# A change to a kernel

A Trainium2 kernel in Tile for eight cores. Each change is traced through the code before it is run; then its result is given, and at the end why.

## The inputs

From the reference program:

~~~python
D_MODEL = 2048
BATCH = 1
SEQ = 512
DEPTH = 1
CHUNK = 64
Q_BLOCK = 128
HEAD_DIM = 128
N_HEADS_DIFF = D_MODEL // 256
DIFF_QK_DIM = HEAD_DIM // 2
N_HEADS_FOX = D_MODEL // 256
WIDTH_DIFF = N_HEADS_DIFF * HEAD_DIM
WIDTH_FOX = N_HEADS_FOX * HEAD_DIM
D_IN_PROJ = 3 * WIDTH_DIFF + 3 * WIDTH_FOX + N_HEADS_FOX
D_FF = 4 * D_MODEL
EPS = 1e-6
OFF_QA = WIDTH_DIFF
OFF_KA = 2 * WIDTH_DIFF
OFF_VA = 3 * WIDTH_DIFF
OFF_QB = 3 * WIDTH_DIFF + WIDTH_FOX
OFF_KB = 3 * WIDTH_DIFF + 2 * WIDTH_FOX
OFF_VB = 3 * WIDTH_DIFF + 3 * WIDTH_FOX
kernel_name = "hybrid_diff_fox_gated_block"
_drawn_inputs = setup_float32
def setup_float32(seed: int = 0) -> dict:
    key = jax.random.key(0)
    ks = jax.random.split(key, 24)
    f32 = jnp.float32
    def dense(k, fan_in, fan_out):
        return jax.random.normal(k, (DEPTH, fan_in, fan_out), f32) * fan_in ** -0.5
    def gain(k, n):
        return 1.0 + 0.05 * jax.random.normal(k, (DEPTH, n), f32)
    def small(k, n, scale=0.01):
        return scale * jax.random.normal(k, (DEPTH, n), f32)
    return {
        "x": jax.random.normal(ks[0], (BATCH, SEQ, D_MODEL), f32),
        "norm_mix": gain(ks[1], D_MODEL),
        "w_in": dense(ks[2], D_MODEL, D_IN_PROJ),
        "b_forget": 2.0 + 0.5 * jax.random.normal(ks[3], (DEPTH, N_HEADS_FOX), f32),
        "qnorm_diff": gain(ks[4], DIFF_QK_DIM),
        "knorm_diff": gain(ks[5], DIFF_QK_DIM),
        "lambda_q1": small(ks[6], DIFF_QK_DIM, 0.1),
        "lambda_k1": small(ks[7], DIFF_QK_DIM, 0.1),
        "lambda_q2": small(ks[8], DIFF_QK_DIM, 0.1),
        "lambda_k2": small(ks[9], DIFF_QK_DIM, 0.1),
        "subln_diff": gain(ks[10], HEAD_DIM),
        "qnorm_fox": gain(ks[11], HEAD_DIM),
        "knorm_fox": gain(ks[12], HEAD_DIM),
        "w_branch_diff": dense(ks[13], WIDTH_DIFF, D_MODEL),
        "w_branch_fox": dense(ks[14], WIDTH_FOX, D_MODEL),
        "w_gate": dense(ks[15], D_MODEL, 2 * D_MODEL),
        "b_gate": small(ks[16], 2 * D_MODEL),
        "w_out": dense(ks[17], D_MODEL, D_MODEL),
        "norm_mlp": gain(ks[18], D_MODEL),
        "w_mlp_up": dense(ks[19], D_MODEL, D_FF),
        "w_mlp_down": dense(ks[20], D_FF, D_MODEL),
    }
def setup_float32(seed=0):
    import zlib
    import numpy as np
    out = dict(_drawn_inputs(seed))
    spreads = {}
    factors = {'qnorm_diff': 3.07,
     'lambda_q1': 132.872,
     'lambda_k2': 166.166,
     'qnorm_fox': 6.37,
     'knorm_fox': 7.322,
     'b_gate': 24.169,
     'lambda_k1': 4.879}
    for name, (base, spread) in spreads.items():
        noise = np.random.default_rng([zlib.crc32(name.encode()), seed]).standard_normal(out[name].shape)
        drawn = base * np.exp(spread * noise) if base else spread * noise
        out[name] = __import__('jax').numpy.asarray(drawn.astype(out[name].dtype))
    for name, factor in factors.items():
        out[name] = (out[name] * factor).astype(out[name].dtype)
    return out
def setup_inputs():
    return {k: jnp.asarray(v).astype(jnp.bfloat16) for k, v in setup_float32(0).items()}
~~~

## The kernel

This version passes the check below.

~~~python
import heapq
from concourse import mybir
import concourse.bass as bass
from concourse.masks import make_identity
ALL = [list(range(8))]
BF = mybir.dt.bfloat16
F32 = mybir.dt.float32
ALU = mybir.AluOpType
AF = mybir.ActivationFunctionType
AX = mybir.AxisListType
EPS = 1e-6
NEG = -1.0e30
SYNC = mybir.DependencyInfo(mybir.DependencyClass.Sync, mybir.DependencyReason.DATA)
def input_shard_spec():
    c = ("core_a", "core_b", "hbm")
    return {
        "x": (None, None, c),
        "norm_mix": (None, c),
        "norm_mlp": (None, c),
        "w_branch_diff": (None, None, c),
        "w_branch_fox": (None, None, c),
        "w_out": (None, None, c),
        "w_mlp_up": (None, None, c),
        "w_mlp_down": (None, c, None),
    }
class Pipe:
    def __init__(self):
        self.now = 0.0
        self.heap = []
        self.n = 0
        self.free = {"A": 0.0, "D": 0.0, "P": 0.0}
    def op(self, e, cost, t):
        self.free[e] = max(self.free[e], t) + cost
        return self.free[e] + 130
    def add(self, gen, ready=None):
        heapq.heappush(self.heap, (self.now if ready is None else ready, self.n, gen))
        self.n += 1
    def step(self, until=None):
        while self.heap and (until is None or self.heap[0][0] <= until):
            ready, _, gen = heapq.heappop(self.heap)
            self.now = max(self.now, ready)
            r = next(gen, None)
            if r is not None:
                self.now += r[0]
                self.add(gen, r[1])
    def mm(self, cost, fn):
        self.step(self.now)
        fn()
        self.now += cost
def kernel(tc, ins, outs):
    nc = tc.nc
    ET = mybir.EngineType
    with (
        tc.manual_schedule(engines={ET.PE, ET.DVE, ET.Activation, ET.Pool, ET.SP}),
        tc.sbuf_pool(name="big", bufs=1) as big,
        tc.sbuf_pool(name="cst", bufs=1) as cst,
        tc.sbuf_pool(name="wk", bufs=1) as wk,
        tc.psum_pool(name="ps", bufs=1) as ps,
    ):
        emit(tc, nc, ins, outs[0], big, cst, wk, ps)
def emit(tc, nc, ins, out, big, cst, wk, ps):
    V, A, P, T, S = nc.vector, nc.scalar, nc.gpsimd, nc.tensor, nc.sync
    def after(inst, earlier):
        tc.add_manual_dep(inst.ins, earlier.ins.name, SYNC, reason="load order")
    w_d = big.tile([128, 16, 385], BF, name="w_d", offset=0)
    w_f = big.tile([128, 16, 384], BF, name="w_f", offset=12320)
    wg = [big.tile([128, 16, 256], BF, name=f"wg{i}", offset=24608 + 8192 * i) for i in range(2)]
    hT = big.tile([128, 8, 2, 512], BF, name="hT", offset=40992)
    orv = [[big.tile([128, 8, 256], BF, name=f"orv{b}{h}", offset=57376 + 4096 * (2 * b + h)) for h in range(2)] for b in range(2)]
    mrv = [[big.tile([128, 8, 256], BF, name=f"mrv{h}{m}", offset=73760 + 4096 * (2 * h + m)) for m in range(2)] for h in range(2)]
    wb = big.tile([128, 16, 256], BF, name="wb", offset=90144)
    wo = big.tile([128, 16, 256], BF, name="wo", offset=98336)
    wu = big.tile([128, 16, 1024], BF, name="wu", offset=106528)
    def psa(nm):
        return ps.tile([128, 512], F32, name=nm, tag="a", bufs=4)
    def pstr(nm):
        return ps.tile([128, 1024], BF, name=nm, tag="tr", bufs=2)
    def pspv(nm):
        return ps.tile([128, 512], F32, name=nm, tag="pv", bufs=2)
    def gather(cc, sem, dst, src, pat="R p f -> S p R f"):
        inc = cc.remote_dma_broadcast_einops(dst, src, remote_sem=sem, repeat=pat)
        cc.wait_inc(sem, inc, acquire=[dst])
    xn = cst.tile([128, 4, 256], BF, name="xn")
    small = cst.tile([128, 2], BF, name="small")
    xsrc = ins["x"][0].rearrange("(t p) c -> p t c", p=128)
    A.dma_start(out=xn[:, 0:2, :], in_=xsrc[:, 0:2, :])
    A.dma_start(out=small[:], in_=ins["norm_mix"][0].rearrange("(k p) -> p k", p=128))
    A.dma_start(out=xn[:, 2:4, :], in_=xsrc[:, 2:4, :])
    pid = nc.sync.partition_id()
    pidv = nc.vector.partition_id()
    wgsrc = ins["w_gate"][0].rearrange("(k p) c -> p k c", p=128)
    def load_gate(b, k0, k1):
        return S.dma_start(out=wg[b][:, k0:k1, :], in_=wgsrc[:, k0:k1, bass.ds(pid * 256 + 2048 * b, 256)])
    load_gate(0, 0, 4)
    load_gate(0, 4, 8)
    wfl = ins["w_in"][0].rearrange("(k p) c -> p k c", p=128)
    ident = cst.tile([128, 128], BF, name="ident")
    make_identity(nc, ident[:])
    ssr = cst.tile([128, 8, 4], F32, name="ssr")
    c1 = tc.collective(
        replica_groups=ALL,
        shared_outs=[ssr[:], hT[:]] + [o[:] for b in orv for o in b] + [m[:] for h in mrv for m in h],
        sems=13,
    )
    cc = c1.__enter__()
    sems = list(cc.sems)
    ones = cst.tile([128, 128], F32, name="ones")
    P.memset(ones[:], 1.0)
    onesb = cst.tile([128, 128], BF, name="onesb")
    P.memset(onesb[:], 1.0)
    expo = cst.tile([128, 4], F32, name="expo")
    P.memset(expo[:], -0.5)
    E = cst.tile([128, 512], F32, name="E")
    P.iota(E[:], pattern=[[1, 512]], base=-384, channel_multiplier=-1, allow_small_or_imprecise_dtypes=True)
    g1 = cst.tile([128, 2], F32, name="g1")
    V.tensor_copy(out=g1[:], in_=small[:])
    warm = psa("warm")
    def warmup(n):
        for _ in range(n):
            T.matmul(warm[:, 0:128], lhsT=ident[:], rhs=ident[:], start=True, stop=True)
    warmup(12)
    xT = cst.tile([128, 2, 512], BF, name="xT")
    hs = [wk.tile([128, 2, 128], BF, name=f"hs{t}") for t in range(4)]
    ss = cst.tile([128, 4], F32, name="ss")
    junk = wk.tile([128, 256], F32, name="junk")
    pth = [ps.tile([128, 1024], BF, name=f"pth{t}", tag="tr" if t < 2 else "pv", bufs=2) for t in range(4)]
    hops = []
    for t in range(4):
        for k in range(2):
            T.transpose(pth[t][:, k * 128 : (k + 1) * 128], xn[:, t, k * 128 : (k + 1) * 128], ident[:])
        hops.append(V.tensor_tensor(out=hs[t][:], in0=pth[t][:, 0:256].rearrange("p (k f) -> p k f", k=2), in1=g1[:].unsqueeze(2).to_broadcast([128, 2, 128]), op=ALU.mult))
        sq_last = A.activation(out=junk[:], in_=xn[:, t, :], func=AF.Square, accum_out=ss[:, t : t + 1])
    wg0_last = load_gate(0, 8, 16)
    after(wg0_last, hops[0])
    for t in range(4):
        gather(cc, sems.pop(0), hT[:, :, :, t * 128 : (t + 1) * 128], hs[t][:], "R p k f -> S p R k f")
        if t == 0:
            gather(cc, sems.pop(0), ssr[:], ss[:])
    for t in range(4):
        V.tensor_copy(out=xT[:, :, t * 128 : (t + 1) * 128], in_=pth[t][:, 0:256].rearrange("p (k f) -> p k f", k=2))
    warmup(16)
    chain = []
    def load(o, i, depth=3):
        d = S.dma_start(out=o, in_=i)
        if len(chain) >= depth:
            after(d, chain[-depth])
        chain.append(d)
        return d
    sm2 = cst.tile([128, 12], BF, name="sm2")
    lamv = cst.tile([128, 4, 64], BF, name="lamv")
    def col(name):
        return ins[name][0].rearrange("(p o) -> p o", o=1)
    bgs = ins["b_gate"][0].rearrange("(b k p) -> p b k", p=128, b=2)
    little = []
    for b in range(2):
        little.append((sm2[:, 8 + 2 * b : 10 + 2 * b], lambda b=b: bgs[:, b, bass.ds(pid * 2, 2)]))
    little.append((sm2[:, 5:6], lambda: ins["b_forget"][:, bass.ds(pid, 1)].broadcast_to([128, 1])))
    for j, nm in ((0, "qnorm_diff"), (1, "knorm_diff")):
        little.append((sm2[0:64, j : j + 1], lambda nm=nm: col(nm)))
        little.append((sm2[64:128, j : j + 1], lambda nm=nm: col(nm)))
    for j, nm in ((2, "qnorm_fox"), (3, "knorm_fox"), (4, "subln_diff")):
        little.append((sm2[:, j : j + 1], lambda nm=nm: col(nm)))
    for j, nm in enumerate(("lambda_q1", "lambda_k1", "lambda_q2", "lambda_k2")):
        little.append((lamv[:, j, :], lambda nm=nm: ins[nm].broadcast_to([128, 64])))
    little.append((sm2[:, 6:8], lambda: ins["norm_mlp"][0].rearrange("(k p) -> p k", p=128)))
    for k0 in (0, 8):
        d = load_gate(1, k0, k0 + 8)
        after(d, wg0_last)
        chain.append(d)
    load(w_d[:, :, 384:385], wfl[:, :, bass.ds(pid + 6144, 1)])
    for k0 in range(0, 16, 4):
        for s in range(3):
            load(w_d[:, k0 : k0 + 4, s * 128 : (s + 1) * 128], wfl[:, k0 : k0 + 4, bass.ds(pid * 128 + 1024 * s, 128)], depth=5)
            if k0 + s < 3:
                o, i = little.pop(0)
                S.dma_start(out=o, in_=i())
    for o, i in little[:7]:
        S.dma_start(out=o, in_=i())
    del little[:7]
    for k0 in (0, 8):
        for s in range(3):
            if little:
                o, i = little.pop(0)
                S.dma_start(out=o, in_=i())
            load(w_f[:, k0 : k0 + 8, s * 128 : (s + 1) * 128], wfl[:, k0 : k0 + 8, bass.ds(pid * 128 + 3072 + 1024 * s, 128)])
    load(wb[:, 0:8, :], ins["w_branch_diff"][0].rearrange("(k p) c -> p k c", p=128))
    load(wb[:, 8:16, :], ins["w_branch_fox"][0].rearrange("(k p) c -> p k c", p=128))
    wosrc = ins["w_out"][0].rearrange("(k p) c -> p k c", p=128)
    for k0 in (0, 8):
        load(wo[:, k0 : k0 + 8, :], wosrc[:, k0 : k0 + 8, :])
    wusrc = ins["w_mlp_up"][0].rearrange("(k p) c -> p k c", p=128)
    def load_up(k0):
        return load(wu[:, k0 : k0 + 2, :], wusrc[:, k0 : k0 + 2, :], depth=2)
    for k0 in range(0, 16, 2):
        load_up(k0)
    M = cst.tile([128, 128], BF, name="M")
    P.memset(M[:], 0.0)
    P.affine_select(out=M[:], in_=M[:], pattern=[[-1, 128]], compare_op=ALU.is_ge, fill=NEG, base=0, channel_multiplier=1)
    U = cst.tile([128, 128], F32, name="U")
    P.memset(U[:], -1.0)
    P.affine_select(out=U[:], in_=U[:], pattern=[[1, 128]], compare_op=ALU.is_ge, fill=0.0, base=0, channel_multiplier=-1)
    sl8 = cst.tile([128, 8], F32, name="sl8")
    for h in range(8):
        P.memset(sl8[:, h : h + 1], 2.0 ** -(h + 1))
    nsl = cst.tile([128, 1], F32, name="nsl")
    V.tensor_copy(out=nsl[:], in_=sl8[:, bass.ds(pidv, 1)])
    A.activation(out=E[:], in_=E[:], func=AF.Abs, scale=nsl[:])
    V.tensor_scalar(out=E[:], in0=E[:], scalar1=-1.0, scalar2=None, op0=ALU.mult)
    V.memset(E[0:64, 448:512], NEG)
    vx = cst.tile([128, 4], F32, name="vx")
    V.tensor_reduce(out=vx[:], in_=ssr[:].rearrange("p r t -> p t r"), axis=AX.X, op=ALU.add)
    V.tensor_scalar(out=vx[:], in0=vx[:], scalar1=1.0 / 2048, scalar2=EPS, op0=ALU.mult, op1=ALU.add)
    r1 = cst.tile([128, 4], F32, name="r1")
    P.tensor_tensor(out=r1[:], in0=vx[:], in1=expo[:], op=ALU.pow)
    evx = cst.tile([128, 4], F32, name="evx")
    V.tensor_scalar(out=evx[:], in0=vx[:], scalar1=EPS, scalar2=None, op0=ALU.mult)
    rhb = cst.tile([128, 4], BF, name="rhb")
    V.tensor_copy(out=rhb[:], in_=r1[:])
    rlo = cst.tile([128, 4], F32, name="rlo")
    V.tensor_tensor(out=rlo[:], in0=r1[:], in1=rhb[:], op=ALU.subtract)
    rd = wk.tile([128, 2, 4, 128], BF, name="rd", tag="rd", bufs=1)
    for j, r in enumerate((rhb, rlo)):
        V.tensor_tensor(out=rd[:, j], in0=ident[:].unsqueeze(1).to_broadcast([128, 4, 128]), in1=r[:].unsqueeze(2).to_broadcast([128, 4, 128]), op=ALU.mult)
    R1 = cst.tile([128, 512], F32, name="R1")
    gz = [big.tile([128, 2, 2, 256], F32, name=f"gz{m}", offset=139296 + 4096 * m) for m in range(2)]
    def gate_evac(b, m, pg, h0=0, h1=2):
        pv, rv = (a[:].rearrange("p (h f) -> p h f", h=2)[:, h0:h1] for a in (pg, R1))
        V.tensor_tensor(out=gz[m][:, h0:h1, b, :], in0=pv, in1=rv, op=ALU.mult)
    pg = [psa(f"pgd{m}") for m in range(2)]
    for t in range(4):
        for k0, k1 in ((0, 8), (8, 16)) if t == 0 else ((0, 16),):
            for m in range(2):
                for k in range(k0, k1):
                    T.matmul(pg[m][:, t * 128 : (t + 1) * 128], lhsT=wg[0][:, k, m * 128 : (m + 1) * 128], rhs=hT[:, k // 2, k % 2, t * 128 : (t + 1) * 128], start=(k == 0), stop=(k == 15))
        if t == 2:
            pR = pspv("pR")
            for j in range(2):
                T.matmul(pR[:], lhsT=onesb[:], rhs=rd[:, j].rearrange("p t f -> p (t f)"), start=(j == 0), stop=(j == 1))
            A.copy(out=R1[:], in_=pR[:])
    for m in range(2):
        gate_evac(0, m, pg[m])
    def fox_gate(m, pgf, h0, h1):
        def one(k):
            c0, c1 = 256 * h0, 256 * h1
            T.matmul(pgf[:, c0:c1], lhsT=wg[1][:, k, m * 128 : (m + 1) * 128], rhs=hT[:, k // 2, k % 2, c0:c1], start=(k == 0), stop=(k == 15))
        return [(131 * (h1 - h0), lambda k=k: one(k)) for k in range(16)]
    def run(todo, n):
        for cost, fn in todo[:n]:
            pipe.mm(cost, fn)
        del todo[:n]
    pipe = Pipe()
    pgf = psa("pgf0")
    run(fox_gate(0, pgf, 0, 2), 16)
    gate_evac(1, 0, pgf)
    hb = cst.tile([128, 4], F32, name="hb")
    V.tensor_scalar(out=hb[:], in0=sm2[:, 8:12], scalar1=0.5, scalar2=None, op0=ALU.mult)
    def tanh(b, m):
        g = gz[m][:, :, b, :]
        A.activation(out=g, in_=g, func=AF.Tanh, bias=hb[:, 2 * b + m : 2 * b + m + 1], scale=0.5)
    for b, m in ((0, 0), (0, 1), (1, 0)):
        tanh(b, m)
    sf = cst.tile([128, 12], F32, name="sf")
    gq = cst.tile([128, 2], F32, name="gq")
    gsub = cst.tile([128, 1], F32, name="gsub")
    neglam = cst.tile([128, 1], F32, name="neglam")
    lsum = cst.tile([128, 2], F32, name="lsum")
    lexp = cst.tile([128, 2], F32, name="lexp")
    V.tensor_copy(out=sf[:, 5:6], in_=sm2[:, 5:6])
    def small_vectors():
        V.tensor_copy(out=sf[:, 0:5], in_=sm2[:, 0:5])
        V.tensor_scalar(out=gq[:, 0:1], in0=sf[:, 0:1], scalar1=sf[:, 1:2], scalar2=64.0**-0.5, op0=ALU.mult, op1=ALU.mult)
        V.tensor_scalar(out=gq[:, 1:2], in0=sf[:, 2:3], scalar1=sf[:, 3:4], scalar2=128.0**-0.5, op0=ALU.mult, op1=ALU.mult)
        V.tensor_scalar(out=gsub[:], in0=sf[:, 4:5], scalar1=0.8 * 128.0**0.5, scalar2=None, op0=ALU.mult)
        small_vec.append(1)
        yield 0, pipe.op("D", 500, pipe.now) + 1500
        ljunk = wk.tile([128, 64], F32, name="ljunk")
        for j in range(2):
            V.tensor_tensor_reduce(out=ljunk[:], in0=lamv[:, 2 * j, :], in1=lamv[:, 2 * j + 1, :], scale=1.0, scalar=0.0, op0=ALU.mult, op1=ALU.add, accum_out=lsum[:, j : j + 1])
        A.activation(out=lexp[:], in_=lsum[:], func=AF.Exp)
        V.tensor_scalar(out=neglam[:], in0=lexp[:, 1:2], scalar1=lexp[:, 0:1], scalar2=-0.2, op0=ALU.subtract, op1=ALU.add)
        V.tensor_copy(out=sf[:, 6:8], in_=sm2[:, 6:8])
        small_done.append(1)
        yield 0, pipe.op("D", 700, pipe.now)
    small_done, small_vec = [], []
    kT = [cst.tile([128, 512], BF, name=f"kT{b}") for b in range(2)]
    vv = [[cst.tile([128, 128], BF, name=f"v{b}{t}") for t in range(4)] for b in range(2)]
    os_ = [[cst.tile([128, 256], BF, name=f"os{b}{h}") for h in range(2)] for b in range(2)]
    cb = cst.tile([128, 512], F32, name="cb")
    osem = {(b, h): sems.pop(0) for b in range(2) for h in range(2)}
    def softmax(lg, bias, n, p, s):
        nl = wk.tile([128, 512], F32, name="nl", bufs=3)
        nm = wk.tile([128, 1], F32, name="nm", bufs=4)
        V.tensor_tensor_reduce(out=nl[:, 0:n], in0=lg, in1=bias, scale=-1.0, scalar=3.0e38, op0=ALU.add, op1=ALU.min, accum_out=nm[:])
        A.activation(out=p, in_=nl[:, 0:n], func=AF.Exp, bias=nm[:], scale=-1.0, accum_out=s)
    y = cst.tile([128, 4], F32, name="y")
    cb_done = []
    o_left = {(b, h): 2 for b in range(2) for h in range(2)}
    pv = [1] * 2
    def forget():
        ya = wk.tile([128, 4], F32, name="ya")
        ydum = wk.tile([128, 4], F32, name="ydum")
        A.activation(out=ya[:], in_=y[:], func=AF.Abs)
        A.activation(out=ya[:], in_=ya[:], func=AF.Exp, scale=-1.0)
        A.activation(out=ya[:], in_=ya[:], func=AF.Ln, bias=1.0)
        A.activation(out=ydum[:], in_=y[:], func=AF.Tanh)
        lf = wk.tile([128, 4], F32, name="lf")
        V.scalar_tensor_tensor(out=lf[:], in0=y[:], scalar=0.0, in1=ya[:], op0=ALU.min, op1=ALU.subtract)
        nx = wk.tile([128, 4], F32, name="nx")
        V.memset(nx[:, 0:1], 0.0)
        for t in range(1, 4):
            V.tensor_tensor(out=nx[:, t : t + 1], in0=nx[:, t - 1 : t], in1=lf[:, t - 1 : t], op=ALU.subtract)
        ul = wk.tile([128, 512], F32, name="ul", tag="rd", bufs=1)
        for t in range(4):
            P.tensor_scalar(out=ul[:, t * 128 : (t + 1) * 128], in0=U[:], scalar1=lf[:, t : t + 1], scalar2=nx[:, t : t + 1], op0=ALU.mult, op1=ALU.add)
        x = pipe.op("A", 1600, pipe.op("A", 200, pipe.now))
        x = pipe.op("P", 1600, pipe.op("D", 700, x))
        pipe.free["A"] += 1280
        yield 0, x + 80
        while not pv:
            yield 0, pipe.now + 200
        pc = pspv("pcum")
        T.matmul(pc[:], lhsT=ones[:], rhs=ul[:], start=True, stop=True)
        A.copy(out=cb[:], in_=pc[:])
        pipe.op("A", 480, pipe.now + 1200)
        cb_done.append(1)
        yield 1050, pipe.now
    def attention(b, t, pq):
        n = (t + 1) * 128
        ns, w = (4, 64) if b == 0 else (2, 128)
        sq = wk.tile([128, 4 * 65], F32, name="sq", bufs=4)
        sqv = sq[:, 0 : ns * (w + 1)].rearrange("p (s w) -> p s w", s=ns)
        P.tensor_copy(out=sqv[:, :, w], in_=evx[:, t : t + 1].to_broadcast([128, ns]))
        yield 0, 0
        A.activation(out=sqv[:, :, 0:w], in_=pq[:, 0:256].rearrange("p (s w) -> p s w", s=ns), func=AF.Square, scale=float(w) ** -0.5)
        A.activation(out=vv[b][t][:], in_=pq[:, 256:384], func=AF.Copy, scale=r1[:, t : t + 1])
        if b == 0:
            A.activation(out=y[:, t : t + 1], in_=pq[:, 384:385], func=AF.Identity, scale=r1[:, t : t + 1], bias=sf[:, 5:6])
        s4 = wk.tile([128, 4], F32, name="s4", bufs=6)
        V.tensor_reduce(out=s4[:, 0:ns], in_=sqv, axis=AX.X, op=ALU.add)
        rs = wk.tile([128, 4], F32, name="rs", bufs=6)
        P.tensor_tensor(out=rs[:, 0:ns], in0=s4[:, 0:ns], in1=expo[:, 0:ns], op=ALU.pow)
        x = pipe.op("A", 260, pipe.now + 190)
        pipe.op("A", 250, x)
        if b == 0:
            pipe.op("A", 100, pipe.now + 190)
        x = pipe.op("D", 340, x)
        yield 0, pipe.op("P", 350 + 160 * ns, x)
        qk = wk.tile([128, 256], BF, name="qk", bufs=3)
        V.tensor_tensor(out=qk[:].rearrange("p (s w) -> p s w", s=ns), in0=pq[:, 0:256].rearrange("p (s w) -> p s w", s=ns), in1=rs[:, 0:ns].unsqueeze(2).to_broadcast([128, ns, w]), op=ALU.mult)
        yield 0, pipe.op("D", 340, pipe.now) + 80
        while not small_vec:
            yield 0, pipe.now + 200
        pt = pstr(f"ptq{b}{t}")
        for j in range(2):
            T.transpose(pt[:, j * 128 : (j + 1) * 128], qk[:, j * 128 : (j + 1) * 128], ident[:])
        qT = wk.tile([128, 128], BF, name="qT", bufs=3)
        V.tensor_scalar(out=qT[:], in0=pt[:, 0:128], scalar1=gq[:, b : b + 1], scalar2=None, op0=ALU.mult)
        A.copy(out=kT[b][:, t * 128 : (t + 1) * 128], in_=pt[:, 128:256])
        x = pipe.now + 330
        yield 130, max(pipe.op("D", 190, x), pipe.op("A", 160, x)) + 80
        while b == 1 and not cb_done:
            yield 0, pipe.now + 300
        s = wk.tile([128, 2], F32, name="s", bufs=6)
        rc = wk.tile([128, 2], F32, name="rc", bufs=6)
        if b == 0:
            p = wk.tile([128, 2, 512], BF, name="p", bufs=3)
            l0 = psa(f"lg{t}")
            l1 = ps.tile([128, 512], F32, name=f"lh{t}", tag="tr", bufs=2) if t > 1 else psa(f"lh{t}")
            lgs = [l0[:, 0:n], l1[:, 0:n]]
            for i, lg in enumerate(lgs):
                T.matmul(lg, lhsT=qT[64 * i : 64 * i + 64, :], rhs=kT[0][64 * i : 64 * i + 64, 0:n], start=True, stop=True)
            for i, lg in enumerate(lgs):
                softmax(lg, E[:, 384 - 128 * t : 512], n, p[:, i, 0:n], s[:, i : i + 1])
            x = pipe.now
            for i in range(2):
                x = max(x, pipe.now + (i + 1) * n / 1.95) + 190
                x = pipe.op("D", 90 + 1.04 * n, x)
                x2 = pipe.op("A", 280 + 0.83 * n, x)
                x = pipe.now
            yield 2 * n / 1.95, x2
            while not small_done:
                yield 0, pipe.now + 200
            V.reciprocal(out=rc[:, 1:2], in_=s[:, 1:2])
            c = wk.tile([128, 1], F32, name="c", bufs=6)
            V.tensor_scalar(out=c[:], in0=rc[:, 1:2], scalar1=s[:, 0:1], scalar2=neglam[:], op0=ALU.mult, op1=ALU.mult)
            es = wk.tile([128, 1], F32, name="es", bufs=6)
            P.tensor_scalar(out=es[:], in0=s[:, 0:1], scalar1=s[:, 0:1], scalar2=128 * EPS, op0=ALU.mult, op1=ALU.mult)
            pc = wk.tile([128, 512], BF, name="pc", bufs=3)
            V.scalar_tensor_tensor(out=pc[:, 0:n], in0=p[:, 1, 0:n], scalar=c[:], in1=p[:, 0, 0:n], op0=ALU.mult, op1=ALU.add)
            yield 0, pipe.op("D", 530 + 1.04 * n, pipe.now) + 80
        else:
            pc = wk.tile([128, 512], BF, name="pf", bufs=2)
            lg = psa(f"lf{t}")
            T.matmul(lg[:, 0:n], lhsT=qT[:], rhs=kT[1][:, 0:n], start=True, stop=False)
            T.matmul(lg[:, n - 128 : n], lhsT=ident[:], rhs=M[:], start=False, stop=True)
            softmax(lg[:, 0:n], cb[:, 0:n], n, pc[:, 0:n], s[:, 0:1])
            x = pipe.op("A", 280 + 0.83 * n, pipe.op("D", 90 + 1.04 * n, pipe.now + n / 1.95 + 260))
            yield n / 1.95 + 66, x + 80
            V.reciprocal(out=rc[:, 0:1], in_=s[:, 0:1])
            pipe.op("D", 80, pipe.now)
        pt = pstr(f"ptp{b}{t}")
        for j in range(t + 1):
            T.transpose(pt[:, j * 128 : (j + 1) * 128], pc[:, j * 128 : (j + 1) * 128], ident[:])
        pT = wk.tile([128, 512], BF, name="pT", bufs=3)
        V.tensor_copy(out=pT[:, 0:n], in_=pt[:, 0:n])
        x = pipe.now + n / 1.95 + 190
        yield n / 1.95, pipe.op("D", 70 + 0.55 * n, x) + 80
        while not pv:
            yield 0, pipe.now + 200
        pv.pop()
        po = pspv(f"po{b}{t}")
        for j in range(t + 1):
            T.matmul(po[:, 0:128], lhsT=pT[:, j * 128 : (j + 1) * 128], rhs=vv[b][j][:], start=(j == 0), stop=(j == t))
        on = wk.tile([128, 128], BF, name="on", bufs=3)
        if b == 0:
            o2 = wk.tile([128, 128], F32, name="o2", bufs=2)
            so = wk.tile([128, 1], F32, name="so", bufs=6)
            A.activation(out=o2[:], in_=po[:, 0:128], func=AF.Square, accum_out=so[:])
            ro = wk.tile([128, 1], F32, name="ro", bufs=6)
            P.tensor_tensor(out=so[:], in0=so[:], in1=es[:], op=ALU.add)
            P.tensor_tensor(out=ro[:], in0=so[:], in1=expo[:, 0:1], op=ALU.pow)
            yield n / 1.95, pipe.op("P", 800, pipe.op("A", 340, pipe.now + n / 1.95 + 190))
            A.activation(out=on[:], in_=po[:, 0:128], func=AF.Copy, scale=ro[:])
            yield 0, pipe.op("A", 200, pipe.now) + 80
        else:
            A.activation(out=on[:], in_=po[:, 0:128], func=AF.Copy, scale=rc[:, 0:1])
            yield n / 1.95, pipe.op("A", 200, pipe.now + n / 1.95 + 190) + 80
        pv.append(1)
        pt = pstr(f"pto{b}{t}")
        T.transpose(pt[:, 0:128], on[:], ident[:])
        dst = os_[b][t // 2][:, (t % 2) * 128 : (t % 2) * 128 + 128]
        if b == 0:
            o_inst = A.activation(out=dst, in_=pt[:, 0:128], func=AF.Copy, scale=gsub[:])
        else:
            o_inst = V.tensor_copy(out=dst, in_=pt[:, 0:128])
        x = pipe.op("D" if b else "A", 190, pipe.now + 260)
        o_left[b, t // 2] -= 1
        if o_left[b, t // 2] == 0:
            pipe.op("P", 50, x)
            gather(cc, osem[b, t // 2], orv[b][t // 2][:], os_[b][t // 2][:])
        yield 66, pipe.now
    pgf = psa("pgf1")
    todo = fox_gate(1, pgf, 0, 1)
    for pair in range(2):
        pq = [psa(f"pqd{2 * pair + i}") for i in range(2)]
        gens = [attention(0, 2 * pair + i, pq[i]) for i in range(2)]
        for g in gens:
            next(g)
        for k in range(16):
            for i in range(2):
                t = 2 * pair + i
                pipe.mm(198, lambda: T.matmul(pq[i][:, 0:385], lhsT=hT[:, k // 2, k % 2, t * 128 : (t + 1) * 128], rhs=w_d[:, k, :], start=(k == 0), stop=(k == 15)))
            if k % 4 == 3 and k < 15:
                run(todo, 6)
        if pair == 0:
            gate_evac(1, 1, pgf, 0, 1)
            pipe.op("D", 350, pipe.now)
            pipe.add(small_vectors(), pipe.now + 1000)
        for i in range(2):
            pipe.add(gens[i])
        if pair == 1:
            pipe.add(forget(), pipe.now + 600)
    for t in range(4):
        pq = psa(f"pqf{t}")
        gen = attention(1, t, pq)
        next(gen)
        for k in range(16):
            pipe.mm(197, lambda: T.matmul(pq[:, 0:384], lhsT=hT[:, k // 2, k % 2, t * 128 : (t + 1) * 128], rhs=w_f[:, k, :], start=(k == 0), stop=(k == 15)))
        pipe.add(gen)
    pgf = psa("pgf1b")
    run(fox_gate(1, pgf, 1, 2), 16)
    gate_evac(1, 1, pgf, 1, 2)
    pipe.op("D", 350, pipe.now + 190)
    tanh(1, 1)
    pipe.op("A", 610, pipe.now + 900)
    ms = [[wk.tile([128, 256], BF, name=f"ms{h}{m}") for m in range(2)] for h in range(2)]
    pb = {}
    def branch(h, m, b):
        if b == 0:
            pb[h, m] = psa(f"pb{h}{m}")
        for k in range(8):
            pipe.mm(131, lambda: T.matmul(pb[h, m][:, b * 256 : (b + 1) * 256], lhsT=wb[:, 8 * b + k, m * 128 : (m + 1) * 128], rhs=orv[b][h][:, k, :], start=(k == 0), stop=(k == 7)))
    for h in range(2):
        for m in range(2):
            branch(h, m, 0)
    pipe.step()
    for h in range(2):
        for m in range(2):
            branch(h, m, 1)
            gm = big.tile([128, 512], F32, name=f"gm{h}{m}", offset=32800 + 2048 * m)
            V.scalar_tensor_tensor(out=gm[:], in0=gz[m][:, h, :, :].rearrange("p b f -> p (b f)"), scalar=1.0, in1=pb[h, m][:], op0=ALU.add, op1=ALU.mult)
            V.tensor_tensor(out=ms[h][m][:], in0=gm[:, 0:256], in1=gm[:, 256:512], op=ALU.add)
            gather(cc, sems.pop(0), mrv[h][m][:], ms[h][m][:])
    c1.__exit__(None, None, None)
    xrv = [[big.tile([128, 8, 256], BF, name=f"xrv{h}{m}", offset=40992 + 4096 * (2 * h + m)) for m in range(2)] for h in range(2)]
    ssr2 = cst.tile([128, 8, 4], F32, name="ssr2")
    c2 = tc.collective(replica_groups=ALL, shared_outs=[x[:] for h in xrv for x in h] + [ssr2[:]], sems=5)
    cc = c2.__enter__()
    sems = list(cc.sems)
    x2T = cst.tile([128, 2, 512], BF, name="x2T")
    sq2 = big.tile([128, 2, 512], BF, name="sq2", offset=94240)
    xs = [[wk.tile([128, 256], BF, name=f"xs{h}{m}") for m in range(2)] for h in range(2)]
    for h in range(2):
        pw = [psa(f"pw{h}{m}") for m in range(2)]
        for mk in range(2):
            for m in range(2):
                for k in range(8):
                    T.matmul(pw[m][:, 0:256], lhsT=wo[:, 2 * k + mk, m * 128 : (m + 1) * 128], rhs=mrv[h][mk][:, k, :], start=(mk == 0 and k == 0), stop=(mk == 1 and k == 7))
        for m in range(2):
            po = pw[m]
            x2 = x2T[:, m, h * 256 : (h + 1) * 256]
            V.scalar_tensor_tensor(out=x2, in0=po[:, 0:256], scalar=0.5, in1=xT[:, m, h * 256 : (h + 1) * 256], op0=ALU.mult, op1=ALU.add)
            V.tensor_scalar(out=xs[h][m][:], in0=x2, scalar1=sf[:, 6 + m : 7 + m], scalar2=None, op0=ALU.mult)
            gather(cc, sems.pop(0), xrv[h][m][:], xs[h][m][:])
            A.activation(out=sq2[:, m, h * 256 : (h + 1) * 256], in_=x2, func=AF.Square)
    u = big.tile([128, 8, 512], BF, name="u", offset=32800)
    wdn = [big.tile([128, 2048], BF, name=f"wdn{k}", offset=4096 * k if k < 6 else 24608 + 4096 * (k - 6)) for k in range(8)]
    wdsrc = ins["w_mlp_down"][0].rearrange("(k p) c -> p k c", p=128)
    ss2 = cst.tile([128, 4], F32, name="ss2")
    xsel = [big.tile([128, 2, 2048], BF, name="xsel0", offset=139296), big.tile([128, 2, 2048], BF, name="xsel1", offset=98336)]
    for x in xsel:
        P.memset(x[:], 0.0)
    v2 = cst.tile([128, 4], F32, name="v2")
    r2 = cst.tile([128, 4], F32, name="r2")
    for h in range(2):
        for mp in range(4):
            pu = psa(f"pu{h}{mp}")
            for j in range(2):
                m = 2 * mp + j
                for mk in range(2):
                    for k in range(8):
                        mm = T.matmul(pu[:, j * 256 : (j + 1) * 256], lhsT=wu[:, 2 * k + mk, m * 128 : (m + 1) * 128], rhs=xrv[h][mk][:, k, :], start=(mk == 0 and k == 0), stop=(mk == 1 and k == 7))
            rl = big.tile([128, 2, 256], F32, name=f"rl{h}{mp}", offset=90144 + 2048 * (mp % 2))
            A.activation(out=rl[:], in_=pu[:].rearrange("p (j f) -> p j f", j=2), func=AF.Relu)
            V.tensor_tensor(out=u[:, 2 * mp : 2 * mp + 2, h * 256 : (h + 1) * 256], in0=rl[:], in1=rl[:], op=ALU.mult)
            if h == 0 and mp == 1:
                for k in range(8):
                    d = load(wdn[k][:], wdsrc[:, k, :])
                    if k == 0:
                        after(d, mm)
                pss = pspv("pss")
                for t in range(4):
                    for m in range(2):
                        T.matmul(pss[:, t : t + 1], lhsT=sq2[:, m, t * 128 : (t + 1) * 128], rhs=onesb[:, 0:1], start=(m == 0), stop=(m == 1))
                V.tensor_copy(out=ss2[:], in_=pss[:, 0:4])
                gather(cc, sems.pop(0), ssr2[:], ss2[:])
                c2.__exit__(None, None, None)
            if h == 1 and mp == 1:
                V.tensor_reduce(out=v2[:], in_=ssr2[:].rearrange("p r t -> p t r"), axis=AX.X, op=ALU.add)
                V.tensor_scalar(out=v2[:], in0=v2[:], scalar1=1.0 / 2048, scalar2=EPS, op0=ALU.mult, op1=ALU.add)
                V.reciprocal(out=r2[:], in_=v2[:])
            if h == 1 and mp in (1, 2):
                for t in (2 * mp - 2, 2 * mp - 1):
                    pt = pstr(f"ptn{t}")
                    for m in range(2):
                        T.transpose(pt[:, m * 128 : (m + 1) * 128], x2T[:, m, t * 128 : (t + 1) * 128], ident[:])
                    V.tensor_scalar(out=xsel[t // 2][:, t % 2, bass.ds(pidv * 256, 256)], in0=pt[:, 0:256], scalar1=v2[:, t : t + 1], scalar2=None, op0=ALU.mult)
    pieces = [(t, q, q + 2) for t in range(3) for q in (0, 2)] + [(3, 0, 2), (3, 2, 3), (3, 3, 3.5), (3, 3.5, 4)]
    np_ = len(pieces)
    arv, frv = [], []
    for i, (t, q0, q1) in enumerate(pieces):
        w = int(64 * (q1 - q0))
        off = 4096 * t + int(1024 * q0)
        arv.append(big.tile([128, 8, w], BF, name=f"arv{i}", offset=57376 + off))
        frv.append(big.tile([128, 8, w], BF, name=f"frv{i}", offset=73760 + off))
    with tc.collective(replica_groups=ALL, shared_outs=[a[:] for a in arv] + [f[:] for f in frv], sems=2 * np_) as cc:
        sems = list(cc.sems)
        evac = {}
        def finish(i):
            t, q0, q1 = pieces[i]
            w = int(64 * (q1 - q0))
            fs = wk.tile([128, w], BF, name=f"fs{i}")
            if t < 3:
                pr = wk.tile([128, 128], F32, name="acc", bufs=2)
                V.tensor_reduce(out=pr[:], in_=arv[i][:].rearrange("p r f -> p f r"), axis=AX.X, op=ALU.add)
            else:
                pr = pspv(f"pr{i}")
                for r in range(8):
                    T.matmul(pr[:, 0:w], lhsT=ident[:], rhs=arv[i][:, r, :], start=(r == 0), stop=(r == 7))
            V.tensor_scalar(out=fs[:], in0=pr[:, 0:w], scalar1=r2[:, t : t + 1], scalar2=None, op0=ALU.mult)
            gather(cc, sems.pop(0), frv[i][:], fs[:])
            if i < np_ - 4:
                store(i)
        def store(i):
            t, q0, q1 = pieces[i]
            return (A if i == np_ - 2 else S).dma_start(out=out[0, t * 128 : (t + 1) * 128, int(512 * q0) : int(512 * q1)].rearrange("p (r f) -> p r f", r=8), in_=frv[i][:])
        def send(i):
            t, q0, q1 = pieces[i]
            w = int(64 * (q1 - q0))
            part = big.tile([128, 8, w], BF, name=f"part{i}", offset=90144 + 4096 * (t % 2) + int(1024 * q0))
            flat = part[:].rearrange("p r f -> p (r f)")
            q = q0
            while q < q1:
                n = int(512 * min(1, q1 - q))
                c = int(512 * q)
                pd = psa(f"pd{t}{q}")
                for k in range(8):
                    T.matmul(pd[:, 0:n], lhsT=u[:, k, t * 128 : (t + 1) * 128], rhs=wdn[k][:, c : c + n], start=(k == 0), stop=(k == 7))
                o = c - int(512 * q0)
                evac[i] = V.tensor_tensor(out=flat[:, o : o + n], in0=pd[:, 0:n], in1=xsel[t // 2][:, t % 2, c : c + n], op=ALU.add)
                q += 1
            sem = sems.pop(0)
            inc = cc.remote_dma_broadcast_einops(arv[i][:], part[:], remote_sem=sem, rearrange="R p S f -> S p R f")
            cc.wait_inc(sem, inc, acquire=[arv[i][:]])
        for i in range(np_):
            send(i)
            if 0 < i < np_ - 2:
                finish(i - 1)
        for i in range(np_ - 3, np_):
            finish(i)
            if i == np_ - 3:
                after(store(i - 1), evac[np_ - 1])
            store(i)
~~~

## The check

Each version is built for the chip and then run in the instruction-level simulator with its race detector on. The run must end, and the outputs must be finite and agree with the reference within bounds. A version can fail by a data race, a semaphore race, a deadlock, NaN or inf, wrong values, a read of memory that it has not written, or a refusal by the build. The simulator fills memory that was never written with NaN and refuses most reads of bytes that still belong to an earlier tile. Tile gives a tile its slot at its first write; tiles of one tag take their slots in the order in which the code first writes them, while other ready work may be reordered; a deadlock over slots is found when the kernel is built.

## Change 1, to the kernel above

~~~diff
--- before.py
+++ after.py
@@ -21,7 +21,7 @@
         "w_branch_fox": (None, None, c),
         "w_out": (None, None, c),
         "w_mlp_up": (None, None, c),
-        "w_mlp_down": (None, c, None),
+        "w_mlp_down": (None, None, c),
     }
 class Pipe:
     def __init__(self):
@@ -355,9 +355,9 @@
             T.transpose(pt[:, j * 128 : (j + 1) * 128], qk[:, j * 128 : (j + 1) * 128], ident[:])
         qT = wk.tile([128, 128], BF, name="qT", bufs=3)
         V.tensor_scalar(out=qT[:], in0=pt[:, 0:128], scalar1=gq[:, b : b + 1], scalar2=None, op0=ALU.mult)
-        A.copy(out=kT[b][:, t * 128 : (t + 1) * 128], in_=pt[:, 128:256])
+        V.tensor_copy(out=kT[b][:, t * 128 : (t + 1) * 128], in_=pt[:, 128:256])
         x = pipe.now + 330
-        yield 130, max(pipe.op("D", 190, x), pipe.op("A", 160, x)) + 80
+        yield 130, pipe.op("D", 190, pipe.op("D", 190, x) - 130) + 80
         while b == 1 and not cb_done:
             yield 0, pipe.now + 300
         s = wk.tile([128, 2], F32, name="s", bufs=6)
@@ -493,12 +493,13 @@
             gather(cc, sems.pop(0), mrv[h][m][:], ms[h][m][:])
     c1.__exit__(None, None, None)
     xrv = [[big.tile([128, 8, 256], BF, name=f"xrv{h}{m}", offset=40992 + 4096 * (2 * h + m)) for m in range(2)] for h in range(2)]
+    ua = [[big.tile([128, 8, 2, 256], BF, name=f"ua0{i}", offset=o) for i, o in enumerate((57376, 65568, 139296, 90144))]]
     ssr2 = cst.tile([128, 8, 4], F32, name="ssr2")
-    c2 = tc.collective(replica_groups=ALL, shared_outs=[x[:] for h in xrv for x in h] + [ssr2[:]], sems=5)
+    c2 = tc.collective(replica_groups=ALL, shared_outs=[x[:] for h in xrv for x in h] + [ssr2[:]] + [a[:] for a in ua[0]], sems=9)
     cc = c2.__enter__()
     sems = list(cc.sems)
     x2T = cst.tile([128, 2, 512], BF, name="x2T")
-    sq2 = big.tile([128, 2, 512], BF, name="sq2", offset=94240)
+    sq2 = wk.tile([128, 2, 512], BF, name="sq2", tag="rd", bufs=1)
     xs = [[wk.tile([128, 256], BF, name=f"xs{h}{m}") for m in range(2)] for h in range(2)]
     for h in range(2):
         pw = [psa(f"pw{h}{m}") for m in range(2)]
@@ -507,20 +508,19 @@
                 for k in range(8):
                     T.matmul(pw[m][:, 0:256], lhsT=wo[:, 2 * k + mk, m * 128 : (m + 1) * 128], rhs=mrv[h][mk][:, k, :], start=(mk == 0 and k == 0), stop=(mk == 1 and k == 7))
         for m in range(2):
-            po = pw[m]
             x2 = x2T[:, m, h * 256 : (h + 1) * 256]
-            V.scalar_tensor_tensor(out=x2, in0=po[:, 0:256], scalar=0.5, in1=xT[:, m, h * 256 : (h + 1) * 256], op0=ALU.mult, op1=ALU.add)
-            V.tensor_scalar(out=xs[h][m][:], in0=x2, scalar1=sf[:, 6 + m : 7 + m], scalar2=None, op0=ALU.mult)
+            V.scalar_tensor_tensor(out=x2, in0=pw[m][:, 0:256], scalar=0.5, in1=xT[:, m, h * 256 : (h + 1) * 256], op0=ALU.mult, op1=ALU.add)
+            last_x = V.tensor_scalar(out=xs[h][m][:], in0=x2, scalar1=sf[:, 6 + m : 7 + m], scalar2=None, op0=ALU.mult)
             gather(cc, sems.pop(0), xrv[h][m][:], xs[h][m][:])
             A.activation(out=sq2[:, m, h * 256 : (h + 1) * 256], in_=x2, func=AF.Square)
-    u = big.tile([128, 8, 512], BF, name="u", offset=32800)
-    wdn = [big.tile([128, 2048], BF, name=f"wdn{k}", offset=4096 * k if k < 6 else 24608 + 4096 * (k - 6)) for k in range(8)]
+    wdn = big.tile([128, 64, 256], BF, name="wdn", offset=0)
     wdsrc = ins["w_mlp_down"][0].rearrange("(k p) c -> p k c", p=128)
+    for k in range(0, 64, 8):
+        d = load(wdn[:, k : k + 8, :], wdsrc[:, k : k + 8, :], depth=2)
+        if k == 0:
+            after(d, last_x)
+    us = [[big.tile([128, 2, 256], BF, name=f"us{h}{i}", offset=32800 + 1024 * (4 * h + i)) for i in range(4)] for h in range(2)]
     ss2 = cst.tile([128, 4], F32, name="ss2")
-    xsel = [big.tile([128, 2, 2048], BF, name="xsel0", offset=139296), big.tile([128, 2, 2048], BF, name="xsel1", offset=98336)]
-    for x in xsel:
-        P.memset(x[:], 0.0)
-    v2 = cst.tile([128, 4], F32, name="v2")
     r2 = cst.tile([128, 4], F32, name="r2")
     for h in range(2):
         for mp in range(4):
@@ -529,85 +529,49 @@
                 m = 2 * mp + j
                 for mk in range(2):
                     for k in range(8):
-                        mm = T.matmul(pu[:, j * 256 : (j + 1) * 256], lhsT=wu[:, 2 * k + mk, m * 128 : (m + 1) * 128], rhs=xrv[h][mk][:, k, :], start=(mk == 0 and k == 0), stop=(mk == 1 and k == 7))
-            rl = big.tile([128, 2, 256], F32, name=f"rl{h}{mp}", offset=90144 + 2048 * (mp % 2))
+                        T.matmul(pu[:, j * 256 : (j + 1) * 256], lhsT=wu[:, 2 * k + mk, m * 128 : (m + 1) * 128], rhs=xrv[h][mk][:, k, :], start=(mk == 0 and k == 0), stop=(mk == 1 and k == 7))
+            rl = wk.tile([128, 2, 256], F32, name=f"rl{h}{mp}", tag="p", bufs=3)
             A.activation(out=rl[:], in_=pu[:].rearrange("p (j f) -> p j f", j=2), func=AF.Relu)
-            V.tensor_tensor(out=u[:, 2 * mp : 2 * mp + 2, h * 256 : (h + 1) * 256], in0=rl[:], in1=rl[:], op=ALU.mult)
-            if h == 0 and mp == 1:
-                for k in range(8):
-                    d = load(wdn[k][:], wdsrc[:, k, :])
-                    if k == 0:
-                        after(d, mm)
+            V.tensor_tensor(out=us[h][mp][:], in0=rl[:], in1=rl[:], op=ALU.mult)
+            gather(cc, sems.pop(0), ua[h][mp][:], us[h][mp][:], "R p j f -> S p R j f")
+            if h == 0 and mp == 0:
                 pss = pspv("pss")
                 for t in range(4):
                     for m in range(2):
                         T.matmul(pss[:, t : t + 1], lhsT=sq2[:, m, t * 128 : (t + 1) * 128], rhs=onesb[:, 0:1], start=(m == 0), stop=(m == 1))
                 V.tensor_copy(out=ss2[:], in_=pss[:, 0:4])
                 gather(cc, sems.pop(0), ssr2[:], ss2[:])
+            if h == 0 and mp == 3:
                 c2.__exit__(None, None, None)
-            if h == 1 and mp == 1:
-                V.tensor_reduce(out=v2[:], in_=ssr2[:].rearrange("p r t -> p t r"), axis=AX.X, op=ALU.add)
-                V.tensor_scalar(out=v2[:], in0=v2[:], scalar1=1.0 / 2048, scalar2=EPS, op0=ALU.mult, op1=ALU.add)
-                V.reciprocal(out=r2[:], in_=v2[:])
+                ua.append([big.tile([128, 8, 2, 256], BF, name=f"ua1{i}", offset=o) for i, o in enumerate((73760, 81952, 98336, 40992))])
+                c3 = tc.collective(replica_groups=ALL, shared_outs=[a[:] for a in ua[1]], sems=4)
+                cc = c3.__enter__()
+                sems = list(cc.sems)
+                x2n = wk.tile([128, 4, 256], BF, name="x2n", tag="rd", bufs=1)
+            if h == 1 and mp == 0:
+                V.tensor_reduce(out=r2[:], in_=ssr2[:].rearrange("p r t -> p t r"), axis=AX.X, op=ALU.add)
+                V.tensor_scalar(out=r2[:], in0=r2[:], scalar1=1.0 / 2048, scalar2=EPS, op0=ALU.mult, op1=ALU.add)
+                V.reciprocal(out=r2[:], in_=r2[:])
             if h == 1 and mp in (1, 2):
                 for t in (2 * mp - 2, 2 * mp - 1):
                     pt = pstr(f"ptn{t}")
                     for m in range(2):
                         T.transpose(pt[:, m * 128 : (m + 1) * 128], x2T[:, m, t * 128 : (t + 1) * 128], ident[:])
-                    V.tensor_scalar(out=xsel[t // 2][:, t % 2, bass.ds(pidv * 256, 256)], in0=pt[:, 0:256], scalar1=v2[:, t : t + 1], scalar2=None, op0=ALU.mult)
-    pieces = [(t, q, q + 2) for t in range(3) for q in (0, 2)] + [(3, 0, 2), (3, 2, 3), (3, 3, 3.5), (3, 3.5, 4)]
-    np_ = len(pieces)
-    arv, frv = [], []
-    for i, (t, q0, q1) in enumerate(pieces):
-        w = int(64 * (q1 - q0))
-        off = 4096 * t + int(1024 * q0)
-        arv.append(big.tile([128, 8, w], BF, name=f"arv{i}", offset=57376 + off))
-        frv.append(big.tile([128, 8, w], BF, name=f"frv{i}", offset=73760 + off))
-    with tc.collective(replica_groups=ALL, shared_outs=[a[:] for a in arv] + [f[:] for f in frv], sems=2 * np_) as cc:
-        sems = list(cc.sems)
-        evac = {}
-        def finish(i):
-            t, q0, q1 = pieces[i]
-            w = int(64 * (q1 - q0))
+                    V.tensor_copy(out=x2n[:, t, :], in_=pt[:, 0:256])
+    c3.__exit__(None, None, None)
+    pieces = [(0, 0, 256), (1, 0, 256), (2, 0, 256), (3, 0, 128), (3, 128, 192), (3, 192, 256)]
+    frv = [big.tile([128, 8, b - a], BF, name=f"frv{i}", offset=106528 + 4096 * t + 16 * a) for i, (t, a, b) in enumerate(pieces)]
+    with tc.collective(replica_groups=ALL, shared_outs=[f[:] for f in frv], sems=len(pieces)) as cc:
+        for i, (t, a, b) in enumerate(pieces):
+            w, c0 = b - a, (t % 2) * 128
+            pd = psa(f"pd{i}")
+            n = 0
+            for mp in range(4):
+                for r in range(8):
+                    for j in range(2):
+                        T.matmul(pd[:, 0:w], lhsT=ua[t // 2][mp][:, r, j, c0 : c0 + 128], rhs=wdn[:, r * 8 + 2 * mp + j, a:b], start=(n == 0), stop=(n == 63))
+                        n += 1
             fs = wk.tile([128, w], BF, name=f"fs{i}")
-            if t < 3:
-                pr = wk.tile([128, 128], F32, name="acc", bufs=2)
-                V.tensor_reduce(out=pr[:], in_=arv[i][:].rearrange("p r f -> p f r"), axis=AX.X, op=ALU.add)
-            else:
-                pr = pspv(f"pr{i}")
-                for r in range(8):
-                    T.matmul(pr[:, 0:w], lhsT=ident[:], rhs=arv[i][:, r, :], start=(r == 0), stop=(r == 7))
-            V.tensor_scalar(out=fs[:], in0=pr[:, 0:w], scalar1=r2[:, t : t + 1], scalar2=None, op0=ALU.mult)
-            gather(cc, sems.pop(0), frv[i][:], fs[:])
-            if i < np_ - 4:
-                store(i)
-        def store(i):
-            t, q0, q1 = pieces[i]
-            return (A if i == np_ - 2 else S).dma_start(out=out[0, t * 128 : (t + 1) * 128, int(512 * q0) : int(512 * q1)].rearrange("p (r f) -> p r f", r=8), in_=frv[i][:])
-        def send(i):
-            t, q0, q1 = pieces[i]
-            w = int(64 * (q1 - q0))
-            part = big.tile([128, 8, w], BF, name=f"part{i}", offset=90144 + 4096 * (t % 2) + int(1024 * q0))
-            flat = part[:].rearrange("p r f -> p (r f)")
-            q = q0
-            while q < q1:
-                n = int(512 * min(1, q1 - q))
-                c = int(512 * q)
-                pd = psa(f"pd{t}{q}")
-                for k in range(8):
-                    T.matmul(pd[:, 0:n], lhsT=u[:, k, t * 128 : (t + 1) * 128], rhs=wdn[k][:, c : c + n], start=(k == 0), stop=(k == 7))
-                o = c - int(512 * q0)
-                evac[i] = V.tensor_tensor(out=flat[:, o : o + n], in0=pd[:, 0:n], in1=xsel[t // 2][:, t % 2, c : c + n], op=ALU.add)
-                q += 1
-            sem = sems.pop(0)
-            inc = cc.remote_dma_broadcast_einops(arv[i][:], part[:], remote_sem=sem, rearrange="R p S f -> S p R f")
-            cc.wait_inc(sem, inc, acquire=[arv[i][:]])
-        for i in range(np_):
-            send(i)
-            if 0 < i < np_ - 2:
-                finish(i - 1)
-        for i in range(np_ - 3, np_):
-            finish(i)
-            if i == np_ - 3:
-                after(store(i - 1), evac[np_ - 1])
-            store(i)
+            V.scalar_tensor_tensor(out=fs[:], in0=pd[:, 0:w], scalar=r2[:, t : t + 1], in1=x2n[:, t, a:b], op0=ALU.mult, op1=ALU.add)
+            gather(cc, cc.sems[i], frv[i][:], fs[:])
+            S.dma_start(out=out[0, t * 128 : (t + 1) * 128, :].rearrange("p (r f) -> p r f", r=8)[:, :, a:b], in_=frv[i][:])
~~~

### Trace

**1. The hunks in order.**
- `input_shard_spec`: `w_mlp_down` changes from row shards [1,1024,2048] to column shards [1,8192,256].
- `attention`: the `kT` evacuation moves from ScalarE to VectorE, and the cost model's ready time changes.
- After `c1`: four `ua0` tiles join `c2`, whose `sems` go from 5 to 9. `sq2` moves to `wk` tag "rd".
- `pw[m]` is used directly, and `last_x` names the last VectorE scaling.
- `wdn` becomes one [128,64,256] tile at 0, loaded earlier. `us` replaces `u`. `xsel` and `v2` go.
- MLP loop: `rl` takes tag "p", each `us` is gathered, `pss` moves to mp 0, `c2` closes at mp 3, `c3` opens with four `ua1` tiles, and `x2n` takes tag "rd".
- Tail: partial sums and their exchange go. Six pieces run 64 matmuls each, one STT, a gather into `frv` over `wu`, and a store.

**2. The `kT` copy.** `V.tensor_copy(out=kT[b]..., in_=pt[:, 128:256])` reads bf16 PSUM and writes bf16 SBUF. The Trainium skill's PSUM page lets VectorE read any dtype there at element alignment; the start is byte 256. The neighbour above, `qT`, reads the same bank on the same engine, so one cross-engine pair on that bank disappears. The logits matmul reads `kT` through a tracked tile. Legal and ordered.

**3. Does the new ready time reorder emission into a slot cycle?** Before, the yield was max(D,A)+80. Now D is charged twice, so with D free the ready time goes from about x+400 to x+590. Tag "a" has 4 slots. In pair 1, `pqd2` and `pqd3` hold two, and `l0`, `l1` of t=0 need two more, so `pqd0` and `pqd1` should both have had their last read (`qk`) emitted.
- The two `qk` steps lie about 990 apart by `350 + 160 * ns` on P.
- The t=0 logits step lay about 550+730=1280 after its own `qk` and now lies about 1470 after it.

Delay moves in the safe direction here. Tag "tr" tiles (`ptq`, `ptp`, `pto`, `lh`) are written and read inside one step, and so are `l0`, `l1`, `lf`. Only `qT`, `p`, `pc`/`pf`, `pT`, `pq` and `po` live across yields. `po` is limited by `pv`. `qT` with 3 buffers can be held while b=1 waits for `cb_done`, but fox projections come 16*197≈3150 apart, and `forget` starts 600 after pair 1. A 190 shift does not visibly stack four of them. The full heap order cannot be enumerated here, so a small risk stays.

**4. Offsets of the new `big` tiles.**
- `wdn`: 64*256*2=32768, bytes 0..32768, over `w_d`, `w_f`, `wg0`. Those were last read by projection and gate matmuls, well before `last_x`.
- `us`: 32800..40992, over `wg1` and `gm` (ends 36896). `gm`'s last reader is the `ms` addition.
- `ua0`: 8*2*256*2=8192 each: 57376 and 65568 (`orv`), 139296..147488 (`gz`), 90144..98336 (`wb`).
- `ua1`: 73760, 81952 (`mrv`), 98336..106528 (`wo`), 40992..49184 (`xrv[0][0]`, `xrv[0][1]`).
- `frv`: 106528 up to 122912, inside `wu` (ends 139296).

No two live tiles overlap. `sq2` and `rl`, which stood inside `wb`'s range, were moved out, so `ua0[3]` is free of them.

**5. Can a peer write a region still being read?** `c2` opens after the `branch` matmuls and `gm` reads, so `orv`, `wb` and `gz` have their last accesses in front of it. `c3` opens at h=0, mp=3 after all four `pu0*` groups; those are the only readers of `xrv[0]`. Matmuls for h=1 read `xrv[1]`, 49184..57376, outside `ua1[3]`. The `wo` and `mrv` readers (`pw`) are earlier still. The last collective opens after the h=1 groups that read `wu`. Each receiving region is listed in `shared_outs`, and its old readers precede the entry in code, so Tile's tracked dependencies cover the hand-over. The builder code for the ready signal is not printed.

**6. Semaphore counts.** `c2`: four `xrv` pops, then `us00`, `ssr2`, `us01`, `us02`, `us03` make 9 of 9. At mp 3 the gather comes before `c2.__exit__`, and `sems` is rebound only afterwards. `c3`: h=1, mp 0..3 pops 4 of 4. Last: `cc.sems[i]`, i=0..5, of 6. Each semaphore meets one transfer.

**7. Tag "rd", one buffer.** The order of first writes is `rd`, `ul`, `sq2`, `x2n`, each 2048 bytes: 2*512*2 and 4*256*2. `ul` is read by the `pcum` matmul before `sq2`. `sq2` is read by `pss` at h=0, mp=0; `x2n` is first written at h=1, mp=1. No holder's last reader follows its successor's first write. `rl` is 2*256*4=2048 in tag "p", where `p` is 2*512*2=2048. Its readers are the two inputs of one multiply directly below, so three slots rotate freely.

**8. `wdn` loads.** k=0 waits for `last_x`, a VectorE instruction that needs nothing later on SP. The others queue behind it on SP and chain two back. Column `c` of [8192,256] viewed `(k p) c -> p k c` gives 64 blocks. All eight loads of eight blocks fill 0..63 before any read.

**9. Indices of the down projection.** Core r's up columns are r*1024 + m*128 + p, with m=2*mp+j. The contraction reads `ua[h][mp][:, r, j, ...]` against `wdn[:, r * 8 + 2 * mp + j]`.
- First: mp 0, r 0, j 0, block 0.
- Middle: mp 2, r 3, j 1, block 24+5=29, row 3712 = 3*1024+5*128.
- Last: mp 3, r 7, j 1, block 63, n=63, which sets stop.

Token halves: t=3 gives h=1, c0=128. Correct.

**10. Arithmetic and operands.** `r2` is 1/(mean+eps), needed once because the squared relu carries the norm factor twice. The old result was (u·w + x2·v)·r2; the new `pd*r2 + x2n` equals it. `r2` is finished in place at h=1, mp=0 from `ssr2`, whose wait acquires it. The STT reads one tensor from PSUM, one from SBUF, and an fp32 [P,1] scalar, so it stays within the single PSUM tensor input. `x2n[:, t, :]` is written for t=0,1 at mp 1 and t=2,3 at mp 2, all 256 columns.

**11. Output cover.** `out` viewed [128,8,256] and cut `[:, :, a:b]`: t=0..2 in full, t=3 as 0..128, 128..192, 192..256. Block r holds core r's columns. `frv[i]` has the matching [128,8,w] shape. Complete, no duplicate.

**12. Space and PSUM.** `fs` sums to 1024 elements as before, `acc` and `v2` vanish, and `big` still ends at 147488. Six `pd` tiles rotate through four banks, each released by its STT before the tile four later.

**13. Weighing.** No fault was followed to an end. The riskiest access is the remote write into `ua1[3]` over `xrv[0]`; it is closed by `c3` being entered only under `if h == 0 and mp == 3`, after the last reader. The remainder is the reordered emission of step 3, which would show as a slot deadlock. The forecast is a pass.

Verdict before the run: it passes the check (chance of passing: 83 in 100).

### Result

The version read memory that it had not written, or went out of bounds.

~~~text
concourse.bass_interp.WorkerFailure: Worker process crashed during simulation: 1 (exit code 1), 2 (exit code 1), 3 (exit code 1), 4 (exit code 1), 5 (exit code 1), 7 (exit code 1), 8 (exit code 1)
Worker 1 raised RuntimeError: Attempt to read data for sbuf tensor orv01_114 (id: 12) accessed memory that's uninitialized
(The other workers' errors are in this exception's `raised`, and on stderr.)
~~~

## Trying a fix

Worker 1's message names `orv01`, that is `orv[0][1]`. No `big` offset is at fault; the order of emission is, a case step 3 did not consider. `V.tensor_copy(out=kT[b]...)` charges D twice, which moves the later steps. Replaying `Pipe`, fox t=1 and diff t=3 both poll at 37470, and the earlier heap number gives fox t=1 the only `pv` token. Diff t=3 gets one near 40154, its `P` step is ready near 42271, and its last step, which emits `gather` for `osem[0, 1]`, only near 43235. `branch(1, 0, 0)` starts near 42514. Its first matmuls are emitted before that `wait_inc`, so nothing holds them. The later bare `pipe.step()` protects only `orv[1]`. A repair can tie each b=0 branch to its gather: `o_left[0, h]` reaching 0 says exactly that, whatever the cost model.

~~~diff
--- before.py
+++ after.py
@@ -482,4 +482,6 @@
             pipe.mm(131, lambda: T.matmul(pb[h, m][:, b * 256 : (b + 1) * 256], lhsT=wb[:, 8 * b + k, m * 128 : (m + 1) * 128], rhs=orv[b][h][:, k, :], start=(k == 0), stop=(k == 7)))
     for h in range(2):
+        while o_left[0, h]:
+            pipe.step(pipe.heap[0][0])
         for m in range(2):
             branch(h, m, 0)
~~~

The loop pops generators until the half's gather is emitted, so the PE reads of `orv[0][h]` follow its declared wait. The heap cannot be empty while `o_left[0, h]` is positive, and polling steps advance the clock. The last logits tile `lf3` is already emitted by then, so the four `pb` tiles in tag "a" gain no new holder. The main risk is a second fault in the rebuilt MLP and its collectives, which the run never reached. Chance of passing: 77 in 100.

The patched version passed the check.

The pass confirms that testing `o_left[0, h]` before the b=0 branches suffices, and the check found no second fault behind the read; the patched version was not run on a chip. It does not prove the replayed times, or that the `kT` hunk alone set the fault off, since no run tested that hunk by itself. The patch cures. It gives up no valid order: a b=0 matmul emitted ahead of its half's gather would read bytes that it had not waited for.

## Why change 1 failed

`cc.wait_inc` by default executes nothing and binds this core's later reads and writes of the `acquire=` buffer. A read written ahead of it waits for nothing. A chip would be harmed: the matmul takes stale SBUF bytes or peer data in flight, giving wrong values. Before the change these lines were protected only by the modelled times, not by any test in the code.

The trace in hindsight. Step 3 went wrong. It asked "Does the new ready time reorder emission into a slot cycle?" and tested only slots. Its 190 shift and its 1280 and 1470 recount correctly, but "Delay moves in the safe direction here" holds only for the slot question. It then left "The full heap order cannot be enumerated here" standing as a residue of slot deadlock. Its list of what lives across yields is also incomplete: `sq`, `rs`, `qk`, `s`, `rc`, `es`, `ro` and `on` do so too, though no fault came of that.

No step asked which straight-line reads depend on a generator having emitted a write. The printed order shows one: the `branch(h, m, 0)` loops come before the bare `pipe.step()`, while the gathers of `orv[0][h]` come at the end of `attention`, with no test of `o_left` between.

Step 5 let Tile's tracked dependencies cover the hand-over of `orv`, and step 4 looked at last readers; neither looked at whether the first reader follows its gather. Step 13 carried the wrong residual risk forward as a slot deadlock. The patched version passed with the rebuilt MLP and its collectives untouched.

To carry over. When a change alters modelled costs or ready times that decide when generators emit, check for every straight-line read of a generator's output that the write, and its `wait_inc`, is emitted first. An explicit test or a full drain assures this whatever the costs; an order that rests on modelled time alone can be right, but has to be recounted after each such change.
